# A change to a kernel

A Trainium2 kernel in raw Bass for eight cores. Each change is traced through the code before it is run; then its result is given, and at the end why.

## The inputs

From the reference program:

~~~python
D_MODEL = 1024
BATCH = 8
SEQ = 2048
DEPTH = 2
DEC_BATCH = 128
DEC_SEQ = 4
PAST_LEN = 16384
PAGE_SIZE = 128
EXPAND = 2
D_MIX = EXPAND * D_MODEL
D_A = D_MIX // 2
D_B = D_MIX - D_A
N_HEADS_A = 8
HEAD_DIM_A = D_A // N_HEADS_A
N_HEADS_B = 8
CONV_A_W = 31
CONV_B_W = 3
D_IN = 3 * D_A + 4 * D_B
RMS_EPS = 1e-6
LN_EPS = 1e-5
kernel_name = "hybrid_conformer_shortconv_decode_step"
def setup_inputs(seed: int = 0) -> dict:
    key = jax.random.key(seed)
    ks = jax.random.split(key, 14)
    f32 = jnp.float32
    x_prompt = jax.random.normal(ks[0], (BATCH, SEQ, D_MODEL), f32)
    x_sample = jax.random.normal(ks[1], (DEC_BATCH, DEC_SEQ, D_MODEL), f32)
    state_conv_a = 0.5 * jax.random.normal(ks[2], (DEPTH, DEC_BATCH, CONV_A_W - 1, D_A), f32)
    state_conv_b = 0.5 * jax.random.normal(ks[3], (DEPTH, DEC_BATCH, CONV_B_W - 1, D_B), f32)
    norm_g = 1.0 + 0.02 * jax.random.normal(ks[4], (DEPTH, D_MODEL), f32)
    w_in = jax.random.normal(ks[5], (DEPTH, D_MODEL, D_IN), f32) * D_MODEL ** -0.5
    conv_a_w = jax.random.normal(ks[6], (DEPTH, CONV_A_W, D_A), f32) * CONV_A_W ** -0.5
    conv_a_b = 0.01 * jax.random.normal(ks[7], (DEPTH, D_A), f32)
    ln_a_g = 1.0 + 0.02 * jax.random.normal(ks[8], (DEPTH, D_A), f32)
    ln_a_b = 0.01 * jax.random.normal(ks[9], (DEPTH, D_A), f32)
    conv_b_w = jax.random.normal(ks[10], (DEPTH, CONV_B_W, D_B), f32) * CONV_B_W ** -0.5
    w_out = jax.random.normal(ks[11], (DEPTH, D_MIX, D_MODEL), f32) * D_MIX ** -0.5
    final_g = 1.0 + 0.02 * jax.random.normal(ks[12], (D_MODEL,), f32)
    return {"x_prompt": x_prompt, "x_sample": x_sample,
            "state_conv_a": state_conv_a, "state_conv_b": state_conv_b,
            "norm_g": norm_g, "w_in": w_in, "conv_a_w": conv_a_w, "conv_a_b": conv_a_b,
            "ln_a_g": ln_a_g, "ln_a_b": ln_a_b, "conv_b_w": conv_b_w, "w_out": w_out,
            "final_g": final_g}
~~~

## The kernel

This version passes the check below. Parts that the changes do not touch are left out, as marked.

~~~python
from contextlib import ExitStack
import numpy as np
import concourse.bass as bass
import concourse.mybir as mybir
from concourse.bass_utils import run_bass_kernel_spmd
F32 = mybir.dt.float32
BF16 = mybir.dt.bfloat16
AF = mybir.ActivationFunctionType
ALU = mybir.AluOpType
N_CORES = 8
D = 1024
DEPTH = 2
SEQ = 2048
NS = 16
DS = 4
NSD = NS * DS
T = SEQ + NSD
KC = 8
WA = 31
WB = 3
RMS_EPS = 1e-6
LN_EPS = 1e-5
BLOCKS = [(0, 424), (424, 424), (848, 424), (1272, 424), (1696, 416)]
NB = len(BLOCKS)
BW = 424
NPL = SEQ - BLOCKS[-1][0]
NW = 10
HP = 16
HQ = NPL // 2
QN = SEQ // 2
UQ = HP + QN
UHN = (WA - 1) * NS
USW = NS * (WA - 1 + DS)
NM = 4
NT = 8
RW = BW + 4 * (NM - 1)
NR = 2
NSQ = 4
VHN = (WB - 1) * NS
VSW = NS * (WB - 1 + DS)
K_SAME = 12
RELAX_INPLACE = False
class Res:
    __slots__ = ("name", "w", "r")
    def __init__(self, name):
        self.name = name
        self.w = None
        self.r = []
class Op:
    __slots__ = ("eng", "fn", "deps", "idx", "sig", "cnt", "chan", "name")
class Prog:
    ENGS = ("pe", "act", "dve", "pool", "sp")
    def __init__(self):
        self.ops = {e: [] for e in self.ENGS}
        self.chan_ops = {}
    def op(self, eng, fn, reads=(), writes=(), chan=None, name="", relaxed=()):
        if not RELAX_INPLACE:
            relaxed = ()
        o = Op()
        o.eng, o.fn, o.chan, o.name = eng, fn, chan, name
        o.sig = False
        o.cnt = 0
        o.idx = len(self.ops[eng])
        deps = set()
        for r in reads:
            if r.w is not None and not (r in relaxed and r.w.eng == eng and r.w.chan is None):
                deps.add(r.w)
        for w in writes:
            rel = w in relaxed
            if w.w is not None and not (rel and w.w.eng == eng and w.w.chan is None):
                deps.add(w.w)
            for x in w.r:
                if not (rel and x.eng == eng and x.chan is None):
                    deps.add(x)
        deps.discard(o)
        keep = []
        for d in deps:
            if d.chan is None and chan is None and d.eng == eng:
                if eng == "pe":
                    continue
                if o.idx - d.idx > K_SAME:
                    continue
            keep.append(d)
            d.sig = True
        o.deps = keep
        for r in reads:
            r.r.append(o)
        for w in writes:
            w.w = o
            w.r = []
        self.ops[eng].append(o)
        if chan is not None:
            self.chan_ops.setdefault(chan, []).append(o)
        return o
# ... lines 95 to 134 left out
def build_nc():
    nc = bass.Bass("TRN2", target_bir_lowering=False)
    P = Prog()
    es = ExitStack()
    def din(name, shape, dt=F32):
        return nc.dram_tensor(name, list(shape), dt, kind="ExternalInput").ap()
    def dout(name, shape, dt=F32):
        return nc.dram_tensor(name, list(shape), dt, kind="ExternalOutput").ap()
# ... lines 143 to 159 left out
    def sb(name, shape, dt):
        return es.enter_context(nc.sbuf_tensor(name, list(shape), dt))
    x_sb = sb("x_sb", [128, KC, T], F32)
# ... lines 163 to 168 left out
    rep = sb("rep", [128, NR, NT, RW], BF16)
# ... lines 170 to 175 left out
    NTH, NSZ, NRR = 2, 6, 2
    th_t = sb("th_t", [128, NTH, BW], F32)
    sz_t = sb("sz_t", [128, NSZ, BW], F32)
    rstd_t = sb("rstd_t", [128, 3, BW], F32)
    rr_t = rstd_t
# ... lines 181 to 192 left out
    vecs = sb("vecs_sb", [128, 72], F32)
# ... lines 194 to 196 left out
    psum = es.enter_context(nc.psum_tensor("ps", [128, 8, 512], F32))
    R = Res
    x_r = [[R(f"x{k}_{b}") for b in range(NB)] for k in range(KC)]
# ... lines 200 to 203 left out
    rep_r = [R(f"rep{i}") for i in range(NR)]
# ... lines 205 to 213 left out
    th_r = [R(f"th{i}") for i in range(NTH)]
    sz_r = [R(f"sz{i}") for i in range(NSZ)]
    rstd_r = [R("rstd0"), R("rstd1"), R("rstd2")]
    rr_r = rstd_r
# ... lines 218 to 222 left out
    vecs_r, cmat_r, cwa_r, cwb_r = R("vecs"), R("cmat"), R("cwa"), R("cwb")
# ... lines 224 to 226 left out
    bank_r = [R(f"bank{i}") for i in range(8)]
    class Rot:
        def __init__(self, ids):
            self.ids = list(ids)
            self.i = 0
        def next(self):
            v = self.ids[self.i % len(self.ids)]
            self.i += 1
            return v
# ... lines 236 to 240 left out
    def chan(name):
        chans.append(name)
        return name
# ... lines 244 to 251 left out
    ch_copy = chan("copy")
    def bank(i, n):
        return psum[:, i, 0:n]
    for b, (c0, n) in enumerate(BLOCKS):
# ... lines 256 to 264 left out
    def w_out_of(l, kk0):
        wseq.extend(w_out_r[l, kk0 + kk] for kk in range(4))
# ... lines 267 to 275 left out
    wstate = {"loaded": 0, "next": 0, "dead": 0}
    def w_load(n, gate=()):
        for _ in range(n):
            i = wstate["loaded"]
            if i >= len(wseq) or i >= wstate["dead"] + NW:
                return
            s = i % NW
            P.op("pool", (lambda e, i=i, s=s: e.dma_start(out=wsl[:, s, :], in_=wseq[i])),
                 reads=list(gate), writes=[w_r[s]], chan=ch_w[s], name=f"wload{i}")
            wstate["loaded"] += 1
    def w_get(k):
        start = wstate["next"]
        wstate["next"] += k
        w_load(start + k - wstate["loaded"])
        assert wstate["loaded"] >= start + k
        return [(start + i) % NW for i in range(k)]
    def w_free(n):
        wstate["dead"] += n
    def mm_group(bk, n, pairs, reads):
        def fn(e):
            ins = None
            for i, (l_, r_) in enumerate(pairs):
                ins = e.matmul(bank(bk, n), lhsT=l_, rhs=r_, start=(i == 0), stop=(i == len(pairs) - 1))
            return ins
        P.op("pe", fn, reads=reads, writes=[bank_r[bk]])
    def proj(slot, b, bk, by_k=False):
        c0, n = BLOCKS[b]
        if by_k:
            for k in range(KC):
                P.op("pe", (lambda e, k=k: e.matmul(bank(bk, n), lhsT=wsl[:, slot, k * 128:(k + 1) * 128], rhs=h_sb[:, k, c0:c0 + n],
                                                    start=(k == 0), stop=(k == KC - 1))),
                     reads=[w_r[slot], h_r[k][b]], writes=[bank_r[bk]])
            return
        mm_group(bk, n, [(wsl[:, slot, k * 128:(k + 1) * 128], h_sb[:, k, c0:c0 + n]) for k in range(KC)],
                 reads=[w_r[slot]] + [h_r[k][b] for k in range(KC)])
    def rms_sq(b, bk):
        c0, n = BLOCKS[b]
        for kp in range(4):
            s = rot_sq.next()
            P.op("act", (lambda e, s=s, kp=kp: e.activation(
                out=sq[:, s, :, 0:n], in_=x_sb[:, 2 * kp:2 * kp + 2, c0:c0 + n], func=AF.Square)),
                reads=[x_r[2 * kp][b], x_r[2 * kp + 1][b]], writes=[sq_r[s]])
            def fn(e, s=s, kp=kp):
                ins = None
                for i in range(2):
                    ins = e.matmul(bank(bk, n), lhsT=ones_s[:], rhs=sq[:, s, i, 0:n],
                                   start=(kp == 0 and i == 0), stop=(kp == 3 and i == 1))
                return ins
            P.op("pe", fn, reads=[sq_r[s], ones_r], writes=[bank_r[bk]])
    def rms_stats(b, bk):
        c0, n = BLOCKS[b]
        rms_sq(b, bk)
        rs = rot_rr.next()
        P.op("act", (lambda e: e.activation(out=rr_t[:, rs, 0:n], in_=bank(bk, n), func=AF.Ln, bias=RMS_EPS)),
             reads=[bank_r[bk]], writes=[rr_r[rs]])
        P.op("act", (lambda e: e.activation(out=rr_t[:, rs, 0:n], in_=rr_t[:, rs, 0:n], func=AF.Exp, scale=-0.5)),
             reads=[rr_r[rs]], writes=[rr_r[rs]])
        return rs
    def rms_apply(gcol0, b, rs, ks=range(KC)):
        c0, n = BLOCKS[b]
        for k in ks:
            P.op("dve", (lambda e, k=k: e.scalar_tensor_tensor(
                out=h_sb[:, k, c0:c0 + n], in0=x_sb[:, k, c0:c0 + n], scalar=vecs[:, gcol0 + k:gcol0 + k + 1],
                in1=rr_t[:, rs, 0:n], op0=ALU.mult, op1=ALU.mult)),
                reads=[x_r[k][b], rr_r[rs], vecs_r], writes=[h_r[k][b]])
    def final_apply(b, rs, ks=range(KC)):
        c0, n = BLOCKS[b]
        for k in ks:
            P.op("dve", (lambda e, k=k: e.scalar_tensor_tensor(
                out=x_sb[:, k, c0:c0 + n], in0=x_sb[:, k, c0:c0 + n], scalar=vecs[:, 64 + k:65 + k],
                in1=rr_t[:, rs, 0:n], op0=ALU.mult, op1=ALU.mult)),
                reads=[x_r[k][b], rr_r[rs], vecs_r], writes=[x_r[k][b]])
            if k % 2:
                P.op("sp", (lambda e, k=k: e.dma_start(out=y_fm[:, k - 1:k + 1, c0:c0 + n], in_=x_sb[:, k - 1:k + 1, c0:c0 + n])),
                     reads=[x_r[k - 1][b], x_r[k][b]], chan=ch_out[k // 2])
    def out_block(b, slots, next_bank, hook=None):
        c0, n = BLOCKS[b]
        for m in range(KC):
            bk = next_bank()
            pairs = [(wsl[:, slots[kk], m * 128:(m + 1) * 128], y_sb[:, kk, c0:c0 + n]) for kk in range(4)]
            mm_group(bk, n, pairs, reads=[w_r[s] for s in slots] + [y_r[kk][b] for kk in range(4)])
            P.op("dve", (lambda e, bk=bk, m=m: e.tensor_tensor(
                out=x_sb[:, m, c0:c0 + n], in0=x_sb[:, m, c0:c0 + n], in1=bank(bk, n), op=ALU.add)),
                reads=[bank_r[bk], x_r[m][b]], writes=[x_r[m][b]])
            if hook is not None:
                hook(m)
    def a_head_prep(l, j):
        s = j % 2
        P.op("dve", (lambda e: e.tensor_tensor(
            out=wc[:, s, :, :].rearrange("r a (c p) -> r a c p", p=2),
            in0=cmat[:, 128:160].rearrange("r (c p) -> r c p", p=2).unsqueeze(1).broadcast_to([128, NM * NT, 16, 2]),
            in1=cw_a[:, j, :].rearrange("r (a p) -> r a p", p=2).unsqueeze(2).broadcast_to([128, NM * NT, 16, 2]), op=ALU.mult)),
            reads=[cmat_r, cwa_r], writes=[wc_r[s]])
    def a_hist_load(l, j):
        P.op("sp", (lambda e: e.dma_start(out=hista[:, j % 2, :], in_=hist_a_d[:, l, j])), writes=[hista_r[j % 2]], chan=ch_hista[j % 2])
    def a_hist(l, j):
        P.op("dve", (lambda e: e.tensor_scalar_mul(out=usam[:, 0:UHN], in0=hista[:, j % 2, 0:UHN], scalar1=2.0)),
             reads=[hista_r[j % 2]], writes=[uh_r])
    def a_samp(j, hf):
        t0 = 32 * hf
        def win(e):
            u = usam[:, t0:t0 + 32]
            return bass.AP(u.tensor, u.offset, [list(u.ap[0]), [NS, WA], [1, 32]])
        P.op("pool", (lambda e: e.tensor_tensor(
            out=prod[:, :, :], in0=win(e), in1=hista[:, j % 2, UHN:UHN + WA].unsqueeze(2).broadcast_to([128, WA, 32]), op=ALU.mult)),
            reads=[us_r, uh_r, hista_r[j % 2]], writes=sq_r[0:3])
        n = WA
        while n > 2:
            h = (n + 1) // 2
            P.op("pool", (lambda e, n=n, h=h: e.tensor_tensor(
                out=prod[:, 0:n - h, :], in0=prod[:, 0:n - h, :], in1=prod[:, h:n, :], op=ALU.add)), reads=sq_r[0:3], writes=sq_r[0:3])
            n = h
        P.op("pool", (lambda e: e.tensor_tensor(out=cbs[:, t0:t0 + 32], in0=prod[:, 0, :], in1=prod[:, 1, :], op=ALU.add)),
             reads=sq_r[0:3], writes=[cbs_r])
    def st_conv(gp, banks):
        ms, rp, n = gp["j"] % 2, gp["rep"], gp["n"]
        gp["bd"] = banks
        for h in range(2):
            def fn(e, h=h):
                ins = None
                for m in range(NM):
                    for q in range(4):
                        t = 4 * h + q
                        off = 4 * (NM - 1 - m)
                        ins = e.matmul(psum[32 * q:32 * q + 32, banks[h], 0:n], lhsT=wc[:, ms, NM * t + m, :], rhs=rep[:, rp, t, off:off + n],
                                       start=(m == 0), stop=(m == NM - 1), tile_position=(0, 32 * q), skip_group_check=True)
                return ins
            P.op("pe", fn, reads=[wc_r[ms], rep_r[rp]], writes=[bank_r[banks[h]]])
        for h in range(2):
            P.op("dve", (lambda e, h=h: e.tensor_copy(cb[:, h, 0:n], bank(banks[h], n))), reads=[bank_r[banks[h]]], writes=[cb_r[h]])
        for i, s in enumerate(gp["sts"]):
            s["bd"] = banks[i]
    def st_mean(gp, i):
        s, n = gp["sts"][i], gp["n"]
        bd, single = s["bd"], len(gp["sts"]) == 1
        nb = BLOCKS[s["b"]][1]
        def fn(e):
            ins = None
            for p in ((0, 1) if single else (i,)):
                c = n * p if single else 0
                for h in range(2):
                    ins = e.matmul(psum[:, bd, c:c + n], lhsT=um[:, 2 * h + p, :], rhs=cb[:, h, 0:n],
                                   start=(h == 0 and c == 0), stop=(h == 1), skip_group_check=True)
            if single:
                ins = e.matmul(psum[:, bd, NPL:nb], lhsT=cmat16[:], rhs=cbs[:], start=False, stop=True, skip_group_check=True)
            return ins
        P.op("pe", fn, reads=cb_r + [um_r] + ([cbs_r, cm16_r] if single else []), writes=[bank_r[bd]])
        s["d2"] = i2 = rot_d2.next()
        cbc = cbias[:, s["l"] * 8 + s["j"]:s["l"] * 8 + s["j"] + 1]
        P.op("act", (lambda e: e.activation(out=d2[:, i2, 0:nb], in_=bank(bd, nb), func=AF.Square, bias=cbc)),
             reads=[bank_r[bd], cbias_r], writes=[d2_r[i2]])
    def st_var_mm(s, bk):
        nb = BLOCKS[s["b"]][1]
        mm_group(bk, nb, [(ones_v[:], d2[:, s["d2"], 0:nb])], reads=[d2_r[s["d2"]], ones_r])
        s["vb"] = bk
    def st_rstd(pair, single):
        ops = []
        if pair:
            vb, n = pair[0]["vb"], BLOCKS[pair[0]["b"]][1]
            for t, s in enumerate(pair):
                s["rstd"], s["rstd_r"] = rstd_t[:, t, 0:n], rstd_r[t]
                ops.append((rstd_t[:, t, 0:n], bank(vb + t, n), [bank_r[vb + t]], [rstd_r[t]]))
        for s in single:
            nb = BLOCKS[s["b"]][1]
            s["rstd"], s["rstd_r"] = rstd_t[:, 2, 0:nb], rstd_r[2]
            ops.append((rstd_t[:, 2, 0:nb], bank(s["vb"], nb), [bank_r[s["vb"]]], [rstd_r[2]]))
        for o, i, rd, wr in ops:
            P.op("act", (lambda e, o=o, i=i: e.activation(out=o, in_=i, func=AF.Ln, bias=LN_EPS)), reads=rd, writes=wr)
            P.op("act", (lambda e, o=o: e.activation(out=o, in_=o, func=AF.Exp, scale=-0.5)), reads=wr, writes=wr)
    def st_tt(s):
        n, bd = BLOCKS[s["b"]][1], s["bd"]
        s["tt"] = it = rot_tt.next()
        cbc = cbias[:, s["l"] * 8 + s["j"]:s["l"] * 8 + s["j"] + 1]
        P.op("dve", (lambda e: e.scalar_tensor_tensor(out=tt_t[:, it, 0:n], in0=bank(bd, n), scalar=cbc, in1=s["rstd"],
                                                      op0=ALU.add, op1=ALU.mult)),
             reads=[bank_r[bd], s["rstd_r"], cbias_r], writes=[tt_r[it]])
    def st_silu(s):
        n, it, o = BLOCKS[s["b"]][1], s["tt"], s["l"] * 8 + s["j"]
        gcol, bcol = vecs[:, 32 + o:33 + o], vecs[:, 48 + o:49 + o]
        P.op("act", (lambda e: e.activation(out=tt_t[:, it, 0:n], in_=tt_t[:, it, 0:n], func=AF.Silu, scale=gcol, bias=bcol)),
             reads=[tt_r[it], vecs_r], writes=[tt_r[it]])
    def st_y(s):
        b, it, isz = s["b"], s["tt"], s["sz"]
        c0, n = BLOCKS[b]
        jj = s["j"] % 4
        P.op("dve", (lambda e: e.tensor_tensor(out=y_sb[:, jj, c0:c0 + n], in0=tt_t[:, it, 0:n], in1=sz_t[:, isz, 0:n], op=ALU.mult)),
             reads=[tt_r[it], sz_r[isz]], writes=[y_r[jj][b]])
    q_conv, q_y, hold = [], [], []
    cur = {}
    def pipe(at, b):
        single = [cur["s"]] if "s" in cur else []
        tail = b == 3 and single and not q_conv and "g" not in cur
        if at == 0:
            if tail:
                st_var_mm(single[0], 7)
                st_rstd([], single)
        elif at == 1:
            if b == 3 and single and not tail:
                st_var_mm(single[0], 7)
            if b in (1, 4) and "g" in cur:
                pair = cur["g"]["sts"]
                for i, s in enumerate(pair):
                    st_var_mm(s, (6 if b == 1 else 2) + i)
                st_rstd(pair, [])
                if b == 4 and single:
                    st_rstd([], single)
            if q_conv and q_conv[0]["at"] == b:
                cur["g"] = q_conv.pop(0)
                st_conv(cur["g"], (6, 7) if b == 2 else (4, 5))
            if b % 2 == 0:
                while q_y:
                    st_y(q_y.pop(0))
            if b == 0 and single:
                st_tt(single[0])
                st_silu(single[0])
        elif at == 2:
            if b in (0, 2, 3) and "g" in cur:
                st_mean(cur["g"], 0)
                if b == 2:
                    cur["s"] = cur.pop("g")["sts"][0]
            if b in (1, 4) and "g" in cur:
                for s in cur["g"]["sts"]:
                    st_tt(s)
            if tail:
                st_tt(single[0])
        else:
            if b in (0, 3) and "g" in cur:
                st_mean(cur["g"], 1)
            if b == 0 and single:
                st_y(cur.pop("s"))
            if b in (1, 4) and "g" in cur:
                for s in cur.pop("g")["sts"]:
                    st_silu(s)
                    q_y.append(s)
            if tail:
                st_silu(single[0])
                q_y.append(cur.pop("s"))
    def a_copy(st):
        b = st["b"]
        last = b == NB - 1
# ... lines 516 to 518 left out
        if b % 2 == 0:
            hold.append({"l": st["l"], "j": st["j"], "sts": [], "n": n, "rep": rot_rep.next(), "at": (3, 0, 2)[b // 2]})
        gp = hold[0]
        gp["sts"].append(st)
        rp = gp["rep"]
        for i in ((0, 1) if last else (b % 2,)):
            for sh in range(4):
                off = HP - 15 + q0 + sh
                P.op("sp", (lambda e, i=i, sh=sh, off=off: e.dma_start(
                    out=rep[64 * i + 16 * sh:64 * i + 16 * sh + 16, rp, :, 0:rn], in_=ubuf[:, i, off:off + rn])),
                    reads=[u_r[b], (u_r[2 * (b // 2) - 2 + i] if b > 1 else pad_r)],
                    writes=[rep_r[rp]] if b % 2 == 0 and i == 0 and sh == 0 else [], chan=ch_rep[rp])
        rep_r[rp].w = P.ops["sp"][-1]
        if last or b % 2:
            q_conv.append(hold.pop())
    def a_th(st):
        n = BLOCKS[st["b"]][1]
        bg = st["banks"][0]
        st["th"] = ith = rot_th.next()
        P.op("act", (lambda e: e.activation(out=th_t[:, ith, 0:n], in_=bank(bg, n), func=AF.Tanh, scale=0.5)),
             reads=[bank_r[bg]], writes=[th_r[ith]])
    def a_u(st):
        j, b, ith, bv = st["j"], st["b"], st["th"], st["banks"][1]
        n = BLOCKS[b][1]
        q0 = HP + BW * (b // 2)
        last = b == NB - 1
        npr = NPL if last else n
        def glu(out, c, d, writes):
            i0, i1 = th_t[:, ith, c:d], psum[:, bv, c:d]
            if len(out.shape) == 3:
                i0, i1 = [v.rearrange("r (p q) -> r p q", p=2) for v in (i0, i1)]
            P.op("dve", (lambda e: e.scalar_tensor_tensor(out=out, in0=i0, scalar=1.0, in1=i1, op0=ALU.add, op1=ALU.mult)),
                 reads=[bank_r[bv], th_r[ith]], writes=writes)
        glu(ubuf[:, :, q0:q0 + HQ] if last else ubuf[:, b % 2, q0:q0 + n], 0, npr, [u_r[b]])
        if last:
            hw = (WA - 1) // 2
            glu(usam[:, UHN:USW], npr, n, [us_r])
            glu(oa_t[:, j, 0:hw], HQ - hw, HQ, [oa_r[j]])
            glu(oa_t[:, j, hw:], npr - hw, n, [oa_r[j]])
        a_copy(st)
    def a_sz(st):
        n = BLOCKS[st["b"]][1]
        bz = st["banks"][2]
        st["sz"] = isz = st["b"] if st["b"] < NB - 1 else NB - 1 + st["j"] % 2
        P.op("act", (lambda e: e.activation(out=sz_t[:, isz, 0:n], in_=bank(bz, n), func=AF.Silu)),
             reads=[bank_r[bz]], writes=[sz_r[isz]])
    def a_state(l, j, b, slots):
        g = j * NB + b
        return {"l": l, "j": j, "b": b, "g": g, "slots": slots,
                "banks": ((2, 3, 1), (0, 2, 3), (1, 0, 2), (3, 1, 2), (0, 1, 0))[b]}
    def a_step(st, pipe, by_k=False):
        b, g = st["b"], st["g"]
        sg, sv, szw = st["slots"]
        bg, bv, bz = st["banks"]
        pipe(0, b)
        proj(sg, b, bg, by_k)
        a_th(st)
        pipe(1, b)
        proj(sv, b, bv)
        a_u(st)
        pipe(2, b)
        proj(szw, b, bz)
        a_sz(st)
        pipe(3, b)
        if b == NB - 1:
            w_free(2)
            w_load(0 if g == NB - 1 and not st["l"] else 1, gate=[th_r[st["th"]]])
            a_samp(st["j"], 0)
            a_samp(st["j"], 1)
            if st["j"] + 1 < 8:
                a_hist_load(st["l"], st["j"] + 1)
            w_free(1)
        else:
            if b == 2:
                w_load((0, 2, 3, 3, 2, 3, 3, 3)[st["j"]], gate=[u_r[2]])
            elif b == 3:
                w_load(1, gate=[th_r[st["th"]]])
    def a_finish(l):
        P.op("dve", (lambda e: e.tensor_scalar_mul(out=oa_t[:], in0=oa_t[:], scalar1=0.5)), reads=oa_r, writes=oa_r)
        P.op("sp", (lambda e: e.dma_start(out=oa_p[:, l], in_=oa_t[:, :, 0:WA - 1])), reads=oa_r, chan=ch_oa)
        P.op("sp", (lambda e: e.dma_start(out=oa_new[:, l], in_=oa_t[:, :, WA - 1:])), reads=oa_r, chan=ch_oa)
    def b_hist(l, j):
        P.op("dve", (lambda e: e.tensor_copy(vsam[:, 0:VHN], histb[:, l, j, :])),
             reads=[histb_r], writes=[vh_r])
    b_pend = []
    def b_flush():
        while b_pend:
            b_taps(b_pend.pop(0))()
    def b_taps(st):
        l, j, b, isz = st
        jj, n = j % 4, BLOCKS[b][1]
        c0 = BLOCKS[b][0]
        last = b == NB - 1
        q0 = HP + BW * (b // 2)
# ... lines 613 to 620 left out
        else:
# ... lines 622 to 624 left out
            seq = [(ac[:, 0:n], vbuf[:, p, q0 - 1:q0 - 1 + n], 0), (ac[:, 0:n], vbuf[:, 1 - p, o1:o1 + n], 1),
                   (ac[:, 0:n], vbuf[:, p, q0:q0 + n], 2)]
        for i, (o, v, k) in enumerate(seq):
            wcol = cw_b[:, l, j, k:k + 1]
            creads = [vs_r, vh_r] if i >= 4 else rd
            if k == 0:
                P.op("dve", (lambda e, o=o, v=v, wcol=wcol: e.tensor_scalar_mul(out=o, in0=v, scalar1=wcol)),
                     reads=creads + [cwb_r], writes=[acr])
            else:
                P.op("dve", (lambda e, o=o, v=v, wcol=wcol: e.scalar_tensor_tensor(
                    out=o, in0=v, scalar=wcol, in1=o, op0=ALU.mult, op1=ALU.add)),
                    reads=creads + [cwb_r, acr], writes=[acr])
        return lambda: P.op("dve", (lambda e: e.tensor_tensor(out=y_sb[:, jj, c0:c0 + n], in0=ac[:, 0:n], in1=sz_t[:, isz, 0:n], op=ALU.mult)),
                            reads=[acr, sz_r[isz]], writes=[y_r[jj][b]])
    def b_step(l, j, b, slots, g=None, mid=None):
        n = BLOCKS[b][1]
        last = b == NB - 1
        npr = NPL if last else n
        s_zb, s_gb, s_gc, s_hb = slots
        if g is None:
            bzb, bgb = [pool_all.next() for _ in range(2)]
        else:
            bzb, bgb, bgc, bhb = (0, 1, 0, 1) if g % 2 else (2, 3, 2, 3)
            pipe(0, b)
        proj(s_zb, b, bzb)
        if b == 2:
            b_hist(l, j)
        if g is not None:
            pipe(1, b)
        isz = b if b < NB - 1 else NB - 1 + j % 2
        P.op("act", (lambda e: e.activation(out=sz_t[:, isz, 0:n], in_=bank(bzb, n), func=AF.Silu)),
             reads=[bank_r[bzb]], writes=[sz_r[isz]])
        proj(s_gb, b, bgb)
        P.op("dve", (lambda e: e.tensor_tensor(out=sz_t[:, isz, 0:n], in0=bank(bgb, n), in1=sz_t[:, isz, 0:n], op=ALU.mult)),
             reads=[bank_r[bgb], sz_r[isz]], writes=[sz_r[isz]])
        if g is not None:
            pipe(2, b)
        if b_pend and b_pend[0][2] % 2:
            b_flush()
        if mid is not None:
            mid()
        if g is None:
            bgc, bhb = [pool_all.next() for _ in range(2)]
        proj(s_gc, b, bgc)
        igc = rot_th.next()
        P.op("act", (lambda e: e.activation(out=th_t[:, igc, 0:n], in_=bank(bgc, n), func=AF.Copy)),
             reads=[bank_r[bgc]], writes=[th_r[igc]])
        proj(s_hb, b, bhb)
        if g is not None:
            pipe(3, b)
        q0 = HP + BW * (b // 2)
        def gate(out, c, d, writes):
            i0, i1 = psum[:, bhb, c:d], th_t[:, igc, c:d]
            if len(out.shape) == 3:
                i0, i1 = [v.rearrange("r (p q) -> r p q", p=2) for v in (i0, i1)]
            P.op("dve", (lambda e: e.tensor_tensor(out=out, in0=i0, in1=i1, op=ALU.mult)),
                 reads=[bank_r[bhb], th_r[igc]], writes=writes)
        gate(vbuf[:, :, q0:q0 + HQ] if last else vbuf[:, b % 2, q0:q0 + n], 0, npr, [v_r[b]])
        if last:
            gate(vsam[:, VHN:], npr, n, [vs_r])
            gate(ob_t[:, j, 0:1], HQ - 1, HQ, [ob_r[j]])
            gate(ob_t[:, j, 1:], npr - 1, n, [ob_r[j]])
        if g is None:
            b_flush()
        b_pend.append((l, j, b, isz))
        if last and g is None:
            b_flush()
    def b_finish(l):
        P.op("sp", (lambda e: e.dma_start(out=ob_p[:, l], in_=ob_t[:, :, 0:WB - 1])), reads=ob_r, chan=ch_ob)
        P.op("sp", (lambda e: e.dma_start(out=ob_new[:, l], in_=ob_t[:, :, WB - 1:])), reads=ob_r, chan=ch_ob)
    rs_of = {}
    w_load(1)
    w_load(2, gate=[x_r[7][0]])
    P.op("pool", (lambda e: e.dma_start(out=um[:], in_=um_d)), reads=[x_r[7][NB - 1]], writes=[um_r], chan=ch_c[5])
    w_load(2)
    def first_head():
        slots = w_get(3)
        sts = [a_state(0, 0, b, slots) for b in range(NB)]
# ... lines 703 to 705 left out
        def stats(b):
            rs_of[b] = rms_stats(b, 6 + b % 2)
        def gproj(b):
            proj(sg, b, sts[b]["banks"][0], True)
        def vz(b):
            proj(sv, b, sts[b]["banks"][1])
            proj(szw, b, sts[b]["banks"][2])
        def evac(b):
            a_th(sts[b])
            a_u(sts[b])
            a_sz(sts[b])
        stats(0)
        P.op("act", lambda e: e.dma_start(out=cw_a[:], in_=cw_a_d[:, 0]), writes=[cwa_r], chan=ch_c[2])
        P.op("act", lambda e: e.dma_start(out=cw_b[:], in_=cw_b_d), writes=[cwb_r], chan=ch_c[3])
        P.op("pe", (lambda e: e.matmul(psum[:, 7, 0:16], lhsT=cmat[:, 0:128], rhs=vecs[:, 16:32], start=True, stop=True)),
             reads=[cmat_r, vecs_r], writes=[bank_r[7]])
        P.op("act", (lambda e: e.activation(out=cbias[:], in_=psum[:, 7, 0:16], func=AF.Copy)),
             reads=[bank_r[7]], writes=[cbias_r])
        rms_apply(0, 0, rs_of[0])
        gproj(0)
        stats(1)
        rms_apply(0, 1, rs_of[1])
        vz(0)
        stats(2)
        rms_apply(0, 2, rs_of[2])
        gproj(1)
        vz(1)
        evac(0)
        evac(1)
        P.op("dve", (lambda e: e.tensor_scalar_mul(out=cmat16[:], in0=cmat[:, 0:128], scalar1=0.5)), reads=[cmat_r], writes=[cm16_r])
        a_head_prep(0, 0)
        stats(3)
        rms_apply(0, 3, rs_of[3])
        gproj(2)
        vz(2)
        stats(4)
        evac(2)
        rms_apply(0, 4, rs_of[4], range(4))
        gproj(3)
        vz(3)
        a_hist_load(0, 0)
        evac(3)
        rms_apply(0, 4, rs_of[4], range(4, 8))
        w_load(1, gate=[u_r[3]])
        a_hist(0, 0)
        def pipe4(at, b):
            if at == 0:
                first.append(q_conv.pop(0))
                st_conv(first[0], (6, 7))
            elif at in (1, 2):
                st_mean(first[0], at - 1)
            else:
                for i, s in enumerate(first[0]["sts"]):
                    st_var_mm(s, 4 + i)
                st_rstd(first[0]["sts"], [])
                a_head_prep(0, 1)
        a_step(sts[NB - 1], pipe4, by_k=True)
    first = []
    def pipe5(at, b):
        pipe(at, b)
        for s in first[0]["sts"]:
            if at == 0:
                st_tt(s)
            elif at == 1:
                st_silu(s)
            elif at == 2:
                st_y(s)
    b0_rot = ((0, 1, 6, 7, 2, 3), (2, 3, 4, 5, 6, 7, 0, 1), (0, 1, 4, 5, 2, 3), (2, 3, 4, 5, 0, 1), (0, 1, 4, 5, 6, 7, 2, 3))
    out_rot = ((0, 2, 3, 1), (1, 0, 2, 3), (3, 1, 0, 2), (0, 3, 2, 1), (2, 3, 1, 0))
    for l in range(DEPTH):
        for j in range(8):
            if l == 0 and j == 0:
                first_head()
                continue
            slots = w_get(7 if j == 4 else 3)
            for b in range(NB):
                st = a_state(l, j, b, slots[0:3])
                def pipe6(at, b):
                    pipe(at, b)
                    if b in (1, 2) and at == 3:
                        rms_apply(l * 8, NB - 1, rs_of[NB - 1], range(4 * b - 4, 4 * b))
                a_step(st, pipe5 if (l, st["g"]) == (0, NB) else pipe6 if j == 0 else pipe, by_k=j == 0)
                if j == 0 and b == 0:
                    rs_of[NB - 1] = rms_stats(NB - 1, 6)
                if j == 4 and b >= 1:
                    out_block(b - 1, slots[3:7], Rot(out_rot[b]).next)
                if j == 5 and b == 0:
                    out_block(NB - 1, out_slots, Rot(out_rot[b]).next)
                    w_free(4)
                if b == 0 and j == 0:
                    a_hist_load(l, j)
                if b == 3:
                    a_hist(l, j)
                    if j + 1 < 8:
                        a_head_prep(l, j + 1)
            if j == 4:
                out_slots = slots[3:7]
        rs_of.clear()
        if l == 0:
            P.op("act", lambda e: e.dma_start(out=histb[:], in_=hist_b_d), writes=[histb_r], chan=ch_c[4])
        for j in range(8):
            outs = j in (0, 3, 7)
# ... lines 808 to 810 left out
            if l == 0 and j in (1, 4):
                if j == 1:
                    P.op("act", lambda e: e.dma_start(out=cw_a[:], in_=cw_a_d[:, 1]), writes=[cwa_r], chan=ch_c[6])
                P.op("act", (lambda e, l2=j // 4: e.dma_start(out=oa_copy[l2], in_=sa_orig[l2, :, DS:WA - 1, :])), chan=ch_copy)
            def norm(b, rs, ks):
                if l + 1 < DEPTH:
                    rms_apply((l + 1) * 8, b, rs, ks)
                else:
                    final_apply(b, rs, ks)
            def out_norm(b):
                if j == 7 and 1 <= b < NB - 1:
                    rs_of[b - 1] = rms_stats(b - 1, pool_all.next())
                def hook(m):
                    if j == 7 and b >= 1:
                        if b == NB - 1 and m == 2:
                            rs_of[b - 1] = rms_stats(b - 1, pool_all.next())
                        if m >= 4:
                            norm(b - 1, rs_of[b - 1], [2 * m - 8, 2 * m - 7])
                out_block(b, slots[4:8], pool_all.next, hook)
            for b in range(NB):
                if j == 0:
                    g = 8 * NB + b
                    b_step(l, j, b, slots[0:4], g)
                    if b == NB - 1:
                        w_free(4)
                    w_load(4)
                    out_block(b, slots[4:8], Rot(b0_rot[b]).next)
                    if b == 1:
                        a_finish(l)
                    if b % 2:
                        b_taps(b_pend.pop(0))()
                    elif b == NB - 1:
                        b_flush()
                else:
                    b_step(l, j, b, slots[0:4], mid=(lambda: out_norm(b - 2)) if outs and b >= 2 else None)
                    if b == NB - 1:
                        w_free(4)
                    w_load(4)
            if outs and j:
                out_norm(NB - 2)
                out_norm(NB - 1)
            if outs:
                w_free(4)
        b_finish(l)
    rs_of[NB - 1] = rms_stats(NB - 1, pool_all.next())
    final_apply(NB - 1, rs_of[NB - 1])
    final_waits = ch_out + [ch_oa, ch_ob, ch_copy]
    sem_ctx = {}
    for e in Prog.ENGS:
        sem_ctx[e] = es.enter_context(nc.semaphore(f"s_{e}"))
    chan_sems = {c: es.enter_context(nc.semaphore(f"c_{c}")) for c in chans}
    block = es.enter_context(nc.Block())
    P.emit(nc, block, sem_ctx, chan_sems, final_waits)
    es.close()
    return nc
_NC_CACHE = {}
def _get_nc():
    if "nc" not in _NC_CACHE:
        _NC_CACHE["nc"] = build_nc()
    return _NC_CACHE["nc"]
def _prep_shared(norm_g, w_in, conv_a_w, conv_a_b, ln_a_g, ln_a_b, conv_b_w, w_out, final_g):
    f = np.float32
    w_in_r = np.ascontiguousarray(
        np.asarray(w_in, f).reshape(DEPTH, KC, 128, 56, 128).transpose(0, 3, 2, 1, 4)).reshape(DEPTH, 56, 128, 1024)
    w_out_r = np.ascontiguousarray(np.asarray(w_out, f).reshape(DEPTH, 16, 128, 1024))
    wa = np.asarray(conv_a_w, f).reshape(DEPTH, WA, 8, 16, NT)
# ... lines 877 to 892 left out
    def pv(v):
        return np.asarray(v, f).reshape(-1, 8, 128).transpose(2, 0, 1).reshape(128, -1)
    vecs = np.ascontiguousarray(np.concatenate(
        [pv(norm_g), pv(conv_a_b), pv(ln_a_g), pv(ln_a_b), pv(np.asarray(final_g, f)[None])], axis=1))
    cmat = np.zeros((128, 160), f)
    cmat[:, 0:128] = np.eye(128, dtype=f) - f(1.0 / 128)
    cmat[:, 128:160] = 0.5 * np.tile(np.repeat(np.eye(16, dtype=f), 2, axis=1), (8, 1))
    return dict(w_in_r=w_in_r, w_out_r=w_out_r, cw_a=cw_a, cw_b=cw_b, vecs=vecs, cmat=cmat, um=um)
def _token_order():
    order = []
    for b in range(0, NB, 2):
        c0 = BLOCKS[b][0]
        c1 = c0 + 2 * BW if b + 1 < NB else SEQ
        order += list(range(c0, c1, 2)) + list(range(c0 + 1, c1, 2))
    return np.asarray(order + list(range(SEQ, T)))
# ... lines 908 to 956 left out
~~~

## The check

Each version is built for the chip and then run in the instruction-level simulator with its race detector on. The run must end, and the outputs must be finite and agree with the reference within bounds. A version can fail by a data race, a semaphore race, a deadlock, NaN or inf, wrong values, a read of memory that it has not written, or a refusal by the build. The simulator fills memory that was never written with NaN and refuses most reads of bytes that still belong to an earlier tile.

## Change 1, to the kernel above

~~~diff
--- before.py
+++ after.py
@@ -338,13 +338,21 @@
                 out=h_sb[:, k, c0:c0 + n], in0=x_sb[:, k, c0:c0 + n], scalar=vecs[:, gcol0 + k:gcol0 + k + 1],
                 in1=rr_t[:, rs, 0:n], op0=ALU.mult, op1=ALU.mult)),
                 reads=[x_r[k][b], rr_r[rs], vecs_r], writes=[h_r[k][b]])
-    def final_apply(b, rs, ks=range(KC)):
+    def final_apply(b, rs, ks=range(KC), eng="dve"):
         c0, n = BLOCKS[b]
         for k in ks:
-            P.op("dve", (lambda e, k=k: e.scalar_tensor_tensor(
-                out=x_sb[:, k, c0:c0 + n], in0=x_sb[:, k, c0:c0 + n], scalar=vecs[:, 64 + k:65 + k],
-                in1=rr_t[:, rs, 0:n], op0=ALU.mult, op1=ALU.mult)),
-                reads=[x_r[k][b], rr_r[rs], vecs_r], writes=[x_r[k][b]])
+            if eng == "pool":
+                P.op("act", (lambda e, k=k: e.activation(
+                    out=x_sb[:, k, c0:c0 + n], in_=x_sb[:, k, c0:c0 + n], func=AF.Copy, scale=vecs[:, 64 + k:65 + k])),
+                    reads=[x_r[k][b], vecs_r], writes=[x_r[k][b]])
+                P.op("pool", (lambda e, k=k: e.tensor_tensor(
+                    out=x_sb[:, k, c0:c0 + n], in0=x_sb[:, k, c0:c0 + n], in1=rr_t[:, rs, 0:n], op=ALU.mult)),
+                    reads=[x_r[k][b], rr_r[rs]], writes=[x_r[k][b]])
+            else:
+                P.op("dve", (lambda e, k=k: e.scalar_tensor_tensor(
+                    out=x_sb[:, k, c0:c0 + n], in0=x_sb[:, k, c0:c0 + n], scalar=vecs[:, 64 + k:65 + k],
+                    in1=rr_t[:, rs, 0:n], op0=ALU.mult, op1=ALU.mult)),
+                    reads=[x_r[k][b], rr_r[rs], vecs_r], writes=[x_r[k][b]])
             if k % 2:
                 P.op("sp", (lambda e, k=k: e.dma_start(out=y_fm[:, k - 1:k + 1, c0:c0 + n], in_=x_sb[:, k - 1:k + 1, c0:c0 + n])),
                      reads=[x_r[k - 1][b], x_r[k][b]], chan=ch_out[k // 2])
@@ -401,10 +409,12 @@
                                        start=(m == 0), stop=(m == NM - 1), tile_position=(0, 32 * q), skip_group_check=True)
                 return ins
             P.op("pe", fn, reads=[wc_r[ms], rep_r[rp]], writes=[bank_r[banks[h]]])
+        for i, s in enumerate(gp["sts"]):
+            s["bd"] = banks[i]
+    def st_cast(gp):
+        banks, n = gp["bd"], gp["n"]
         for h in range(2):
             P.op("dve", (lambda e, h=h: e.tensor_copy(cb[:, h, 0:n], bank(banks[h], n))), reads=[bank_r[banks[h]]], writes=[cb_r[h]])
-        for i, s in enumerate(gp["sts"]):
-            s["bd"] = banks[i]
     def st_mean(gp, i):
         s, n = gp["sts"][i], gp["n"]
         bd, single = s["bd"], len(gp["sts"]) == 1
@@ -431,10 +441,10 @@
     def st_rstd(pair, single):
         ops = []
         if pair:
-            vb, n = pair[0]["vb"], BLOCKS[pair[0]["b"]][1]
+            n = BLOCKS[pair[0]["b"]][1]
             for t, s in enumerate(pair):
                 s["rstd"], s["rstd_r"] = rstd_t[:, t, 0:n], rstd_r[t]
-                ops.append((rstd_t[:, t, 0:n], bank(vb + t, n), [bank_r[vb + t]], [rstd_r[t]]))
+                ops.append((rstd_t[:, t, 0:n], bank(s["vb"], n), [bank_r[s["vb"]]], [rstd_r[t]]))
         for s in single:
             nb = BLOCKS[s["b"]][1]
             s["rstd"], s["rstd_r"] = rstd_t[:, 2, 0:nb], rstd_r[2]
@@ -462,45 +472,50 @@
              reads=[tt_r[it], sz_r[isz]], writes=[y_r[jj][b]])
     q_conv, q_y, hold = [], [], []
     cur = {}
-    def pipe(at, b):
+    def pipe(at, b, alone=True, hook=None):
         single = [cur["s"]] if "s" in cur else []
         tail = b == 3 and single and not q_conv and "g" not in cur
         if at == 0:
             if tail:
                 st_var_mm(single[0], 7)
                 st_rstd([], single)
+            if b in (1, 4) and "g" in cur:
+                st_mean(cur["g"], 1)
         elif at == 1:
             if b == 3 and single and not tail:
                 st_var_mm(single[0], 7)
             if b in (1, 4) and "g" in cur:
                 pair = cur["g"]["sts"]
                 for i, s in enumerate(pair):
-                    st_var_mm(s, (6 if b == 1 else 2) + i)
+                    st_var_mm(s, ((1, 7) if b == 1 and alone else (6, 7) if b == 1 else (2, 3))[i])
                 st_rstd(pair, [])
                 if b == 4 and single:
                     st_rstd([], single)
+            if b % 2 == 0:
+                while q_y:
+                    st_y(q_y.pop(0))
+            if hook is not None:
+                hook()
+            if b == 0 and single:
+                st_tt(single[0])
+                st_silu(single[0])
+        elif at == 1.5:
             if q_conv and q_conv[0]["at"] == b:
                 cur["g"] = q_conv.pop(0)
                 st_conv(cur["g"], (6, 7) if b == 2 else (4, 5))
-            if b % 2 == 0:
-                while q_y:
-                    st_y(q_y.pop(0))
-            if b == 0 and single:
-                st_tt(single[0])
-                st_silu(single[0])
         elif at == 2:
-            if b in (0, 2, 3) and "g" in cur:
-                st_mean(cur["g"], 0)
-                if b == 2:
-                    cur["s"] = cur.pop("g")["sts"][0]
             if b in (1, 4) and "g" in cur:
                 for s in cur["g"]["sts"]:
                     st_tt(s)
             if tail:
                 st_tt(single[0])
+            if b in (0, 2, 3) and "g" in cur:
+                st_cast(cur["g"])
         else:
-            if b in (0, 3) and "g" in cur:
-                st_mean(cur["g"], 1)
+            if b in (0, 2, 3) and "g" in cur:
+                st_mean(cur["g"], 0)
+                if b == 2:
+                    cur["s"] = cur.pop("g")["sts"][0]
             if b == 0 and single:
                 st_y(cur.pop("s"))
             if b in (1, 4) and "g" in cur:
@@ -575,24 +590,22 @@
         a_th(st)
         pipe(1, b)
         proj(sv, b, bv)
+        pipe(1.5, b)
         a_u(st)
         pipe(2, b)
         proj(szw, b, bz)
         a_sz(st)
         pipe(3, b)
         if b == NB - 1:
-            w_free(2)
-            w_load(0 if g == NB - 1 and not st["l"] else 1, gate=[th_r[st["th"]]])
+            w_free(3)
             a_samp(st["j"], 0)
+            w_load(2)
             a_samp(st["j"], 1)
             if st["j"] + 1 < 8:
                 a_hist_load(st["l"], st["j"] + 1)
-            w_free(1)
         else:
             if b == 2:
                 w_load((0, 2, 3, 3, 2, 3, 3, 3)[st["j"]], gate=[u_r[2]])
-            elif b == 3:
-                w_load(1, gate=[th_r[st["th"]]])
     def a_finish(l):
         P.op("dve", (lambda e: e.tensor_scalar_mul(out=oa_t[:], in0=oa_t[:], scalar1=0.5)), reads=oa_r, writes=oa_r)
         P.op("sp", (lambda e: e.dma_start(out=oa_p[:, l], in_=oa_t[:, :, 0:WA - 1])), reads=oa_r, chan=ch_oa)
@@ -644,20 +657,24 @@
         if g is None:
             bzb, bgb = [pool_all.next() for _ in range(2)]
         else:
-            bzb, bgb, bgc, bhb = (0, 1, 0, 1) if g % 2 else (2, 3, 2, 3)
-            pipe(0, b)
+            bzb, bgb, bgc, bhb = ((2, 3, 0, 1), (0, 1, 2, 3), (0, 1, 2, 3), (2, 3, 0, 1), (0, 1, 2, 3))[b]
+            pipe(0, b, False)
         proj(s_zb, b, bzb)
         if b == 2:
             b_hist(l, j)
+        isz = b if b < NB - 1 else NB - 1 + j % 2
+        def silu_z():
+            P.op("act", (lambda e: e.activation(out=sz_t[:, isz, 0:n], in_=bank(bzb, n), func=AF.Silu)),
+                 reads=[bank_r[bzb]], writes=[sz_r[isz]])
         if g is not None:
-            pipe(1, b)
-        isz = b if b < NB - 1 else NB - 1 + j % 2
-        P.op("act", (lambda e: e.activation(out=sz_t[:, isz, 0:n], in_=bank(bzb, n), func=AF.Silu)),
-             reads=[bank_r[bzb]], writes=[sz_r[isz]])
+            pipe(1, b, False, silu_z)
+        else:
+            silu_z()
         proj(s_gb, b, bgb)
         P.op("dve", (lambda e: e.tensor_tensor(out=sz_t[:, isz, 0:n], in0=bank(bgb, n), in1=sz_t[:, isz, 0:n], op=ALU.mult)),
              reads=[bank_r[bgb], sz_r[isz]], writes=[sz_r[isz]])
         if g is not None:
+            pipe(1.5, b)
             pipe(2, b)
         if b_pend and b_pend[0][2] % 2:
             b_flush()
@@ -745,16 +762,17 @@
         vz(3)
         a_hist_load(0, 0)
         evac(3)
-        rms_apply(0, 4, rs_of[4], range(4, 8))
         w_load(1, gate=[u_r[3]])
-        a_hist(0, 0)
         def pipe4(at, b):
             if at == 0:
                 first.append(q_conv.pop(0))
                 st_conv(first[0], (6, 7))
+                st_cast(first[0])
+                rms_apply(0, 4, rs_of[4], range(4, 8))
+                a_hist(0, 0)
             elif at in (1, 2):
                 st_mean(first[0], at - 1)
-            else:
+            elif at == 3:
                 for i, s in enumerate(first[0]["sts"]):
                     st_var_mm(s, 4 + i)
                 st_rstd(first[0]["sts"], [])
@@ -770,7 +788,7 @@
                 st_silu(s)
             elif at == 2:
                 st_y(s)
-    b0_rot = ((0, 1, 6, 7, 2, 3), (2, 3, 4, 5, 6, 7, 0, 1), (0, 1, 4, 5, 2, 3), (2, 3, 4, 5, 0, 1), (0, 1, 4, 5, 6, 7, 2, 3))
+    b0_rot = ((2, 3, 6, 7, 0, 1), (0, 1, 4, 5, 6, 7, 2, 3), (0, 1, 4, 5, 2, 3), (2, 3, 4, 5, 0, 1), (0, 1, 4, 5, 6, 7, 2, 3))
     out_rot = ((0, 2, 3, 1), (1, 0, 2, 3), (3, 1, 0, 2), (0, 3, 2, 1), (2, 3, 1, 0))
     for l in range(DEPTH):
         for j in range(8):
@@ -820,11 +838,19 @@
             def out_norm(b):
                 if j == 7 and 1 <= b < NB - 1:
                     rs_of[b - 1] = rms_stats(b - 1, pool_all.next())
+                late = l + 1 == DEPTH and b >= NB - 2
+                if j == 7 and late and b == NB - 2:
+                    final_apply(b - 1, rs_of[b - 1], range(4), "pool")
                 def hook(m):
                     if j == 7 and b >= 1:
                         if b == NB - 1 and m == 2:
                             rs_of[b - 1] = rms_stats(b - 1, pool_all.next())
-                        if m >= 4:
+                            if late:
+                                final_apply(b - 1, rs_of[b - 1], range(4), "pool")
+                        if late:
+                            if m == KC - 1:
+                                final_apply(b - 1, rs_of[b - 1], range(4, KC))
+                        elif m >= 4:
                             norm(b - 1, rs_of[b - 1], [2 * m - 8, 2 * m - 7])
                 out_block(b, slots[4:8], pool_all.next, hook)
             for b in range(NB):
@@ -846,12 +872,13 @@
                     if b == NB - 1:
                         w_free(4)
                     w_load(4)
+            if j == 7:
+                b_finish(l)
             if outs and j:
                 out_norm(NB - 2)
                 out_norm(NB - 1)
             if outs:
                 w_free(4)
-        b_finish(l)
     rs_of[NB - 1] = rms_stats(NB - 1, pool_all.next())
     final_apply(NB - 1, rs_of[NB - 1])
     final_waits = ch_out + [ch_oa, ch_ob, ch_copy]
~~~

### Trace

1. Hunks in order.
- `final_apply`: new `eng="pool"` path, an ACT Copy with pointer scale in place on `x_sb`, then a Pool multiply by `rr_t`.
- `st_conv`/`st_cast`: the bank-to-`cb` copies become a separate stage.
- `st_rstd`: reads each `s["vb"]`.
- `pipe`: conv moves to at 1.5, cast to at 2, `st_mean(0)` to at 3, `st_mean(1)` to at 0 of the next block; variance banks (1,7), (6,7) or (2,3); new `hook`.
- `a_step`: adds `pipe(1.5)`; changes the `w_free`/`w_load` counts.
- `b_step`: new bank table for j=0; `silu_z` becomes a hook.
- `first_head`: `rms_apply(0, 4, .., range(4, 8))` and `a_hist` move into `pipe4` at 0.
- `b0_rot`: rows 0 and 1 changed.
- `out_norm`: late final norm; `b_finish` moves earlier.

2. Dependency model. `Prog.op` derives waits from `Res` read/write lists, so reordering keeps cross-engine waits; the dangers are program-order clobbers and unlisted accesses. Same-engine waits are dropped when `o.idx - d.idx > K_SAME`. `emit`, parts of `first_head`, `a_copy`, `b_taps` and the `rot_*` sizes are left out.

3. A-phase banks. Block banks (bg,bv,bz): b0 (2,3,1), b1 (0,2,3), b2 (1,0,2), b3 (3,1,2), b4 (0,1,0). Groups: blocks 0,1 at 3; blocks 2,3 at 0 of the next head; block 4 at 2 of the next head.
- b0: 1.5 conv to 4,5; 2 cast; 3 mean(0) into 4; `st_y(cur.pop("s"))`. `st_tt(single)` at b0 at 1 frees bank 6.
- b1: at 0 mean(1) into 5 from `cb`. Was `cb` overwritten in between? The next cast is at b2 at 2, so no. At 1: variance into 1 and 7. Bank 1 was b0's bz, already read by `a_sz`; b1 uses 0,2,3. `st_rstd` reads both at once, before b2's `proj(sg)` rewrites bank 1. In j=4, `out_block` uses 0 to 3 only after the step.
- b2: conv to 6,7, cast, mean(0) into 6 at 3, group becomes `cur["s"]`.
- b3: single variance into 7 (its `d2` was made at b2 at 3); conv to 4,5; mean(0).
- b4: at 0 mean(1); at 1 variance into 2,3, free since b4 uses 0,1,0; single rstd reads 7.
No live bank is overwritten here.

4. `d2` slots. Old order: single (b2, read b3 at 1), pair0, pair1 (b3). New: single made at b2 at 3, read b3 at 1; pair0 at b3 at 3, pair1 at b4 at 0, both read at b4 at 1. At most two are live, so the rotation needs no more than the two slots a pair always needed.

5. `tail` test: `not q_conv and "g" not in cur` at b3. In A heads `q_conv` holds the blocks 0,1 group at at 0 and 1, and `"g"` is set from 1.5 on; tail stays false. In B j=0 `q_conv` is empty at b3, so tail is true throughout.

6. `cbs`, `usam`, `sz`. The single mean reads `cbs` at b2 at 3; `a_samp` rewrites it at b4, later. `sz` slot 2 is written by `a_sz` at b2; the pair (2,3) of the previous head is consumed by `st_y` at b2 at 1, earlier. Slot 3 likewise. Slots 0,1 are consumed at next b0 at 1 (head 0's of layer 0 at 2, in `pipe5`), before `a_sz` or, in `b_step`, before `hook()`, which follows the `q_y` loop. B j=0 b4 writes slot 4 while head 7's single holds slot 4+1=5.

7. j=0, l=1: `rms_stats(NB - 1, 6)` after b0 uses bank 6; no single is pending, and `rr` use is unchanged. `pipe6` ignores 1.5 except via `pipe`. Does the `rr` slot survive until `rms_apply` at b1, b2 at 3? At j=0 no group exists before b3, so no `st_rstd` writes it.

8. `first_head`. `pipe4(0, 4)` runs before `proj(sg, 4, 0, by_k)`, so `h` chunks 4 to 7 are written before they are read. `a_hist(0,0)` follows `a_hist_load(0,0)` and precedes `a_samp`. At 1.5 neither `in (1, 2)` nor `== 3` matches. At 3 variance goes to 4,5 and rstd to slots 0,1. Then head 1 b0 with `pipe5`: at 0 `st_tt` reads 6,7 and rstd 0,1; conv to 4,5 at 1.5 comes after those rstd reads. Closed.

9. B j=0 banks. b0 (2,3,0,1): conv 4,5 at 1.5, single freed from 6 at 1; `b0_rot[0]` = 2,3,6,7,0,1 avoids 4,5. Bank 5 holds conv output already cast, bank 4 the mean. b1 (0,1,2,3): mean(1) into 5, variance into 6,7 as `alone` is False, `st_tt` at 2 frees 4,5 before `b0_rot[1]` uses them. b2: conv 6,7, mean into 6 at 3; `b0_rot[2]` avoids 6,7. b3 (2,3,0,1): variance into 7, `st_tt` at 2; rotation avoids 6,7. `pipe(2, b)` and `pipe(3, b)` take `alone=True`, used only at 1. `out_block` at j=0 needs `y_sb` of heads 4 to 7: pair (0,1) by `st_y` at b0 at 1, pair (2,3) at b2 at 1, single at b4 at 1; each precedes its block's `out_block`. The pair's `st_silu` is at b1 at 3, as needed.

10. Weights. `w_load` stops at `dead + NW`, and `w_get` loads any shortfall. Head 0: dead 3, loaded at least 5+1, then 2 more. At j=4, start 12, dead 12, need 19 ≤ 22. At j=5, start 19, dead 15, need 22 ≤ 25. The assert holds. `w_free(3)` follows `proj(szw, 4, bz)`, so each reload lists `w_r[s]` after all readers. The Pool queue's loads wait only on earlier PE ops, so no cycle forms.

11. Late final norm, l=1, j=7. b=3: stats(2), then pool path on chunks 0 to 3 of block 2, DVE on 4 to 7 at m=7. b=4: stats(3) at m=2, same split. Is block 3's `x_sb` complete by then? `out_norm(3)` finished its `out_block(3)` first. The ACT write follows the ACT `Square` reads of the same `x_r` within 12 ops, so waits are kept. Pool reads `x_r` and `rr_r`, both listed, both SBUF; the SP store lists both chunks. `rr` slot of block 2 is last read at b=3 m=7, before stats(3). Blocks 0,1 (b=1,2) keep the old path. Each chunk is scaled once.

12. Legality of the ACT op. `func=AF.Copy, scale=vecs[:, 64 + k:65 + k]` is a `[128,1]` fp32 SBUF pointer. The Trainium skill, ScalarE: Activation LUTs, allows scale and bias as per-partition pointers; ScalarE activation tables notes that Copy gets special operand handling in the back end without listing a limit. The documented pointer form covers this scale, and no pointer bias is passed. Pool `tensor_tensor` in fp32 touches the same partitions per core.

13. `b_finish` after the j=7 block loop: all `ob_t` writes come from `gate` at b4, earlier, and `reads=ob_r` orders the stores.

14. Weighing. No clobber, missing wait or cycle was found. The riskiest new access is the in-place ACT Copy on `x_sb` followed by Pool and the store, closed by `reads=[x_r[k][b], rr_r[rs]], writes=[x_r[k][b]]`; a build refusal of the pointer-scale Copy is the residual risk. The version is expected to pass.

Verdict before the run: it passes the check (chance of passing: 77 in 100).

### Result

The version failed with a semaphore race.

~~~text
SemaphoreRace: DVE (I-10742) waits for semaphore $144 c_rep0 >= 192, which can be met by SP (I-14654) (incremented it to 144), SP (I-14655) (incremented it to 160), SP (I-14656) (incremented it to 176), SP (I-14657) (incremented it to 192) and also by SP (I-14658) (incremented it to 208), SP (I-14659) (incremented it to 224), SP (I-14660) (incremented it to 240), SP (I-14661) (incremented it to 256): on hardware the wait may pass after either.
~~~

## Trying a fix

The DVE wait for c_rep0 >= 192 is the write of `u_r[2]` in head 1's `a_u`. Head 0's block 4 makes eight copies into slot 0: after the 128 of blocks 0 and 1, the four with i=0, which read `u_r[2]`, end at 192; the four with i=1 give 208 to 256. Nothing orders those four after the first four or after the wait. Before the change, DVE's bank-to-`cb` copies stood ahead of `a_u`; they wait for `st_conv`, which needs all eight. Moving `st_cast` to stage 2 put them behind `a_u`. Block 0 has the same slip: its write of `u_r[0]` counts block 2's copies but not block 3's. DVE must again follow the conv before both writes. Casting at 1.5 for blocks 0 and 2 supplies that; block 3 writes `u_r[3]`, whose readers end their groups, so its cast stays.

~~~diff
--- before.py
+++ after.py
@@ -504,4 +504,6 @@
                 cur["g"] = q_conv.pop(0)
                 st_conv(cur["g"], (6, 7) if b == 2 else (4, 5))
+                if b != 3:
+                    st_cast(cur["g"])
         elif at == 2:
             if b in (1, 4) and "g" in cur:
@@ -510,5 +512,5 @@
             if tail:
                 st_tt(single[0])
-            if b in (0, 2, 3) and "g" in cur:
+            if b == 3 and "g" in cur:
                 st_cast(cur["g"])
         else:
~~~

The casts wait for a conv that has waited for the whole copy group, so both partial counts are settled before `a_u`. The conv does not need that `a_u`, so no cycle forms, and `cb` was last read by the mean at stage 0 of block 1 or 4. No count or space changes. The remaining risk is a second fault hidden by the first, above all in the late final norm with its pointer-scaled ACT Copy. Chance of passing: 85 in 100.

The patched version passed the check.

The patched version passed (it was not run on a chip), which bears out the cast at 1.5; block 0's was not tested alone. It is a cure: blocks 0 and 2 give up casting behind `a_u`, while `st_conv` stays at 1.5. "DVE must again follow the conv" is too strong: listing both source blocks for each copy in `a_copy` might do. The forecast's "last read by the mean at stage 0 of block 1 or 4" misses head 1: there `pipe4` reads `cb` at stage 2. Naming slot 0 rests on the left-out `rot_rep`, and how each dependency becomes a wait for a count rests on the left-out `emit`.

## Why change 1 failed

The Trainium skill, DMA: Bandwidth & Descriptors, states the rule: completion is not FIFO, and later DMAs on a shared semaphore can fill the count.

In the passing kernel `st_conv` ran in `pipe(1, b)`, before `proj(sv, b, bv)`. It waited on `rep_r[rp].w`, the group's last DMA, and `glu` followed it both through the `cb` copies and through bank `bv`. The change removed both orders.

A chip is exposed too: `glu` could overwrite `ubuf` columns, likely the halo, that a DMA still reads (not run).

The trace in hindsight. Step 2 went wrong: "`Prog.op` derives waits from `Res` read/write lists, so reordering keeps cross-engine waits; the dangers are program-order clobbers and unlisted accesses." It assumed that a kept wait is a sound wait. A wait on the fourth of eight DMAs on `ch_rep[rp]` is kept yet ambiguous.

No step visited the dependencies in the printed part of `a_copy`. Its `reads=[u_r[b], (u_r[2 * (b // 2) - 2 + i] if b > 1 else pad_r)]` and `rep_r[rp].w = P.ops["sp"][-1]` show that a reader of `rep` waits for the full count, which a writer of `u_r[2]` does not.

Step 3 recorded "b2: conv to 6,7, cast" and checked only banks and `cb`. It did not place `a_u` in that order.

Step 14's "No clobber, missing wait or cycle was found" inherits the gap. Its residual risk, refusal of the pointer-scale Copy, did not occur: the patched version keeps that Copy and passed.

Step 10's "The Pool queue's loads wait only on earlier PE ops" is also false, though not the cause: loads with `gate=[u_r[2]]` or `gate=[u_r[3]]` wait for the DVE `glu` as well.

To carry over. When a stage that waits for the last DMA on a shared semaphore moves later, find every instruction that waits for only part of that semaphore's DMAs. Check that it still follows the full count by some path, or that the increments it does not count are ordered after its wait or after the increments it counts.
